# A change to a kernel

A Trainium2 kernel in raw Bass. Each change is traced through the code before it is run; then its result is given, and at the end why.

## The inputs

From the reference program:

~~~python
D_MODEL = 1024
BATCH = 1
SEQ = 512
DEPTH = 2
N_EVEN = (DEPTH + 1) // 2
N_ODD = DEPTH // 2
D_FF = 2816
RMS_EPS = 1e-6
ROPE_THETA = 10000.0
GLA_HEADS = 4
GLA_DK = 64
GLA_DV = 128
GLA_GATE_RANK = 16
GLA_GATE_TAU = 16.0
GLA_CHUNK = 64
POOL_WINDOWS = (2, 4, 8, 16)
POOL_GROUPS = 4
POOL_GROUP_DIM = 128
POOL_DIM = POOL_GROUPS * POOL_GROUP_DIM
ATT_HEADS = 8
ATT_KV_HEADS = 2
ATT_HEAD_DIM = 128
IDX_HEADS = 4
IDX_DIM = 64
TOPK_MAX = 256
Q_BLOCK = 128
EVEN_SIZES = (GLA_HEADS * GLA_DK, GLA_HEADS * GLA_DK, GLA_HEADS * GLA_DV, GLA_HEADS * GLA_DV, GLA_GATE_RANK, POOL_DIM)
EVEN_IN = sum(EVEN_SIZES)
EVEN_SPLITS = tuple(int(s) for s in np.cumsum(EVEN_SIZES)[:-1])
EVEN_MIX = GLA_HEADS * GLA_DV + POOL_DIM
ODD_SIZES = (ATT_HEADS * ATT_HEAD_DIM, ATT_KV_HEADS * ATT_HEAD_DIM, ATT_KV_HEADS * ATT_HEAD_DIM, IDX_HEADS * IDX_DIM, IDX_DIM, IDX_HEADS)
ODD_IN = sum(ODD_SIZES)
ODD_SPLITS = tuple(int(s) for s in np.cumsum(ODD_SIZES)[:-1])
CHUNK = 64
def setup_inputs(seed=0):
    out = dict(first_inputs(seed))
    for name, value in second_inputs(seed + 1).items():
        if name != "x":
            out[name + "_2"] = value
    return out
def setup_inputs(seed=0):
    import zlib
    import numpy as np
    out = dict(_drawn_inputs(seed))
    spreads = {}
    factors = {'ffn1_norm': 3.213,
     'ffn2_norm': 4.175,
     'gla_out_norm': 14.901,
     'pool_scale': 10.645,
     'final_norm': 2.782,
     'ada_b_2': 3.18,
     'a_norm_w_2': 3.113,
     'b_qn_w_2': 8.0,
     'b_kn_w_2': 8.0}
    for name, (base, spread) in spreads.items():
        noise = np.random.default_rng([zlib.crc32(name.encode()), seed]).standard_normal(out[name].shape)
        drawn = base * np.exp(spread * noise) if base else spread * noise
        out[name] = __import__('jax').numpy.asarray(drawn.astype(out[name].dtype))
    for name, factor in factors.items():
        out[name] = (out[name] * factor).astype(out[name].dtype)
    return out
~~~

## The kernel

This version passes the check below. Parts that the changes do not touch are left out, as marked.

~~~python
from contextlib import ExitStack
import concourse.bass as bass
from concourse import mybir
ALU = mybir.AluOpType
ACT = mybir.ActivationFunctionType
AX = mybir.AxisListType
F32 = mybir.dt.float32
F32R = mybir.dt.float32r
I32 = mybir.dt.int32
P = 128
T = 512
D = 1024
# ... lines 13 to 31 left out
FOX_HEADS, FOX_DH = 16, 64
INV_BLOCK = 16
INV_PART = 64
RAW, SPLIT, BANKS = 4, 4, 4
# ... lines 36 to 66 left out
class Steps:
    def __init__(self, sem, names, lead=0):
        self.sem, self.names, self.n, self.lead = sem, list(names), len(names), lead
        self.at = {name: k + 1 + lead for k, name in enumerate(self.names)}
        assert len(self.at) == self.n
        self.next = 0
    def done(self, name):
        assert self.names[self.next % self.n] == name, (name, self.names[self.next % self.n])
        self.next += 1
        return self.sem, 1
    def after(self, name, turn=0):
        return self.sem, turn * self.n + self.at[name]
    def turns_before(self, turn):
        return self.sem, turn * self.n + self.lead
# ... lines 81 to 84 left out
def first_and_second_block(nc, a, out):
    with ExitStack() as ctx:
        def sem(name):
            return ctx.enter_context(nc.semaphore(name))
# ... lines 89 to 108 left out
        sq = [tile(f"sq{k}", 46 + k) for k in range(2)]
# ... lines 110 to 116 left out
        ident, ones, ones64 = sb("ident", P), sb("ones", P), sb("ones64", P)
# ... lines 118 to 129 left out
        eps_c, half_pi, nfox_b, dt_b, neg_a, eps2_c, eps_qk = (small[:, k:k + 1] for k in range(7))
# ... lines 131 to 145 left out
        bank = [ctx.enter_context(nc.psum_tensor(f"bank{k}", [P, T], F32)) for k in range(8)]
# ... lines 147 to 150 left out
        block_done = sem("block_done")
        tile_free = sem("tile_free")
# ... lines 153 to 170 left out
        both_added, three_added, low_added, all_added = (sem(f"{n}_added") for n in ("both", "three", "low", "all"))
# ... lines 172 to 298 left out
        def down_act(act, b0, kts, after, begun=0):
# ... lines 300 to 316 left out
        def down_dve(dve, b0, t0, kts, scale, after=None, begun=0, behind=None):
# ... lines 318 to 443 left out
            def after(k):
                fold_hi(act, gain, k, ready, count0)
                square_act(act, r, k, ready, count0)
            return after
        def fold_dve(dve, gain, run, ready, count0):
            def after(k):
                dve.wait_ge(ready, count0 + k)
                dve.wait_ge(x_hi_done, KT * run + k + 1)
                x = slice(k * T, k * T + T)
                dve.scalar_tensor_tensor(x_lo[:, x], hres[:, x], gain[:, k:k + 1], x_hi[:, x].bitcast(F32),
                                         ALU.mult, ALU.subtract).then_inc(x_ready, 1)
# ... lines 455 to 504 left out
        def ffn_sp(sp, f, wi, wo, behind=None):
            b0, _ = BASE[f"ffn{f}"]
            def own(o, i=0, n=0, raws=0):
# ... lines 508 to 653 left out
        def ffn_dve(dve, f, r, after, first=None, gain=None):
# ... lines 655 to 814 left out
        def seven_pe(pe, f, one):
# ... lines 816 to 842 left out
            pe.sem_inc(block_done, 2 * SEVEN_N)
# ... lines 844 to 848 left out
        def left_act(act, f, n):
# ... lines 850 to 853 left out
            else:
                act.wait_ge(block_done, b - 3 + SPLIT + 1)
            act.activation(w_hi[slot_of(f, 1)][:, RIGHT_H], w_raw[raw_of(b) % RAW][:, LEFT_H], ACT.Copy).then_inc(left_hi, 1)
        def both_act(act, f, n):
# ... lines 858 to 861 left out
            else:
                act.wait_ge(block_done, seven_block(f, 0) - 2 + SPLIT + 1)
            act.activation(w_hi[slot_of(f, 2)][:, LEFT_H], w_both[:], ACT.Copy).then_inc(both_hi, 1)
        def row_act(act, f, n):
# ... lines 866 to 869 left out
            else:
                act.wait_ge(block_done, b - 4 + SPLIT + 1)
            act.activation(w_hi[slot_of(f, 0)][:], w_raw[raw_of(b) % RAW][:], ACT.Copy).then_inc(row_hi, 1)
        def low_act(act, f, n):
# ... lines 874 to 877 left out
            else:
                act.wait_ge(block_done, b - 1 + SPLIT + 1)
# ... lines 880 to 901 left out
        def seven_h_hi(act, f, n):
            act.wait_ge(prod_done, seven_pair(f, n))
            if n == OWN_LAST:
                act.wait_ge(own_lo, 4 * SEVEN.index(f) + 4)
            act.activation(h_hi[:, col(seven_col(SEVEN_AT + n))], prod[(SEVEN_AT + n) % 2][:], ACT.Copy).then_inc(h_hi_done, 1)
        def next_hi(act, f, k):
# ... lines 908 to 911 left out
            act.activation(w_hi[b % SPLIT][:], w_raw[raw_of(b) % RAW][:], ACT.Copy).then_inc(w_hi_done, 1)
        def seven_act(act, f):
# ... lines 914 to 918 left out
            def high(s):
                act.wait_ge(prod_done, pair + s)
                if s == 1:
                    act.wait_ge(own_lo, 4 * SEVEN.index(f) + 3)
# ... lines 923 to 938 left out
            for n in range(SEVEN_N):
                if n + 1 < SEVEN_N:
                    row_act(act, f, n + 1)
                else:
                    act.sem_inc(w_hi_done, 2 * SEVEN_N)
# ... lines 944 to 1010 left out
        def seven_dve(dve, f):
# ... lines 1012 to 1014 left out
            def gate(s):
                o = o0 + 2 * s
                dve.wait_ge(block_done, SPLIT + b0 + o + 1)
                dve.tensor_tensor(gate_s[s][:], bank[(t0 + o) % BANKS][:], rstd[:], ALU.mult).then_inc(tile_free, 1)
            def up(s):
                o = o0 + 2 * s + 1
                dve.wait_ge(block_done, SPLIT + b0 + o + 1)
# ... lines 1022 to 1053 left out
            for n in range(1, SEVEN_N):
# ... lines 1055 to 1063 left out
                else:
                    dve.sem_inc(w_lo_done, 2 * SEVEN_N)
# ... lines 1066 to 1085 left out
            dve.wait_ge(rstd_ones, SEVEN.index(f) + 1)
# ... lines 1087 to 1129 left out
        class Gla:
# ... lines 1131 to 1159 left out
            pool = Steps(sem("gla_pool"), ["ones", "reset"] + [n for g in (3, 2, 1, 0) for n in gla_windows(g)])
# ... lines 1161 to 1179 left out
        def gla_pe(pe, run, r):
            G, s = Gla, Gla.pe
            def project(n, part=None):
                if not part:
                    pe.wait_ge(tile_free, G.t0 + GLA_BLOCKS.index(n) + 1)
                products(pe, gla_block(n), gla_bank(n)[:], x_of(x_hi), x_of(x_lo), range(KT), True, True, part=part, parts=4)
            def v_turned(h):
                pe.wait_ge(*gla_taken(f"v{h}"))
                if h >= 2:
                    pe.wait_ge(*G.act.after(f"vt{h - 2}"))
                for t in range(TT):
                    mm = pe.transpose(bank[4 + h % 2][:, t * P:t * P + P], G.v[h][:, t * P:t * P + P], ident[:])
                mm.then_inc(*s.done(f"vt{h}"))
            def key_values(m):
                pe.wait_ge(*G.act.after(f"vt{2 * m + 1}"))
# ... lines 1195 to 1205 left out
            def scores(h):
                m, r = h // 2, slice(64 * (h % 2), 64 * (h % 2) + 64)
                pe.wait_ge(*(G.dve.after(f"pr{h - 2}") if h >= 2 else G.act.after(f"vt{h + 2}")))
# ... lines 1209 to 1227 left out
            def squares_summed(h):
                pe.wait_ge(*G.act.after(f"sq{h}"))
                pe.wait_ge(*G.dve.after(f"pw{5 - h}" if h >= 2 else f"add1{(6, 5)[h]}"))
                pe.matmul(bank[6 + h % 2][:], ones[:], G.o_sq[h % 2][:], start=True, stop=True).then_inc(*s.done(f"sum{h}"))
# ... lines 1232 to 1301 left out
            def part(q, kts, first, last):
# ... lines 1303 to 1314 left out
                if last:
                    mm.then_inc(block_done, 1)
# ... lines 1317 to 1323 left out
        def gla_act(act, r, after):
# ... lines 1325 to 1330 left out
            for m in range(2):
                gb = par[:, R_GATEB + m:R_GATEB + m + 1]
                act.wait_ge(*G.pe.after(f"z{m}"))
                act.activation(G.zb[m][:], bank[4 + m][:], ACT.Identity, bias=gb).then_inc(*s.done(f"zb{m}"))
                act.activation(G.az[m][:], bank[4 + m][:], ACT.Abs, bias=gb).then_inc(*s.done(f"az{m}"))
            for m in range(2):
                act.wait_ge(*s.after(f"az{m}"))
                act.activation(G.rel[m][:], G.az[m][:], ACT.Exp, scale=-1.0).then_inc(*s.done(f"ez{m}"))
            for m in range(2):
                act.wait_ge(*s.after(f"ez{m}"))
                act.activation(G.az[m][:], G.rel[m][:], ACT.Ln, bias=1.0).then_inc(*s.done(f"lz{m}"))
            split(4)
            for m in range(2):
                tau = 1.0 / GLA_TAU
                act.wait_ge(*G.dve.after(f"rel{m}"))
                act.activation(G.zb[m][:], G.rel[m][:], ACT.Exp, scale=tau).then_inc(*s.done(f"eq{m}"))
                act.activation(G.az[m][:], G.rel[m][:], ACT.Exp, scale=-tau).then_inc(*s.done(f"ek{m}"))
                act.activation(G.e_mid[m], c3(G.cum[m])[:, :, 31], ACT.Exp, scale=tau).then_inc(*s.done(f"e_mid{m}"))
                act.activation(G.e_all[m], c3(G.cum[m])[:, :, 63], ACT.Exp, scale=tau).then_inc(*s.done(f"e_all{m}"))
                act.wait_ge(*G.dve.after(f"end{m}"))
                act.activation(G.e_end[m], G.end[m], ACT.Exp, scale=tau).then_inc(*s.done(f"e_end{m}"))
            split(5)
            split(6)
            def v_copied(h):
                act.wait_ge(*G.pe.after(f"vt{h}"))
                act.activation(gla_v_all[:, :].rearrange("p (t c) -> p t c", c=T)[:, :, h * P:h * P + P],
                               bank[4 + h % 2][:, :].rearrange("p (t c) -> p t c", c=P), ACT.Copy).then_inc(*s.done(f"vt{h}"))
# ... lines 1358 to 1369 left out
            def squares(*heads):
                for h in heads:
# ... lines 1372 to 1374 left out
                    act.activation(G.o_sq[h % 2][:], bank[4 + h % 2][:], ACT.Square).then_inc(*s.done(f"sq{h}"))
                for h in heads:
                    act.activation(G.o_n[h][:], bank[4 + h % 2][:], ACT.Copy, scale=par[:, R_GLAN + h:R_GLAN + h + 1]).then_inc(*s.done(f"oc{h}"))
            def logarithms(*heads):
                for h in heads:
                    act.wait_ge(*G.pe.after(f"sum{h}"))
                    act.activation(G.o_rs[h][:], bank[6 + h % 2][:], ACT.Ln, bias=eps_c, scale=1.0 / P).then_inc(*s.done(f"ln{h}"))
# ... lines 1382 to 1393 left out
            for h in range(4):
                act.wait_ge(*s.after(f"ln{h}"))
                act.activation(G.o_rs[h][:], G.o_rs[h][:], ACT.Exp, scale=-0.5).then_inc(*s.done(f"rs{h}"))
# ... lines 1397 to 1408 left out
        def gla_dve(dve, r, after):
            G, s = Gla, Gla.dve
            def taken(n):
                u = GLA_BLOCKS.index(n)
                split_lo(dve, G.b0 + u + AHEAD)
                dve.wait_ge(block_done, SPLIT + G.b0 + u + 1)
# ... lines 1415 to 1512 left out
            for q in range(KT):
# ... lines 1514 to 1516 left out
                dve.wait_ge(block_done, SPLIT + b + q + 1)
# ... lines 1518 to 1520 left out
        def gla_pool(pool):
            G, s = Gla, Gla.pool
            pool.wait_ge(*gla_taken("a"))
            pool.memset(G.reset[:], 1.0).then_inc(*s.done("ones"))
            pool.wait_ge(*s.after("ones"))
# ... lines 1526 to 1549 left out
        class Dsa:
# ... lines 1551 to 1554 left out
            bias = [tile(f"dsa_bias{t}", 16 + t, dt=F32R) for t in range(TT)]
# ... lines 1556 to 1625 left out
        def dsa_pe(pe, run, r):
# ... lines 1627 to 1631 left out
            def swap(r):
                pe.wait_ge(*dsa_taken(S.ropes.index(r)))
# ... lines 1634 to 1642 left out
            def index(t):
                for h in range(IDX_HEADS):
                    x = slice(64 * (h % 2), 64 * (h % 2) + 64)
                    if t > 1:
                        pe.wait_ge(*S.act.after(f"rl{t - 1}{h}"))
                    pe.matmul(bank[4 + h][:], S.qi[h // 2][x, t * P:t * P + P], S.kk[x, :], start=True, stop=True).then_inc(*s.done(f"is{t}{h}"))
# ... lines 1649 to 1660 left out
            def values_turned():
                for f in range(2):
# ... lines 1663 to 1666 left out
                    mm.then_inc(*s.done(f"vt{f}"))
            def scores(u):
# ... lines 1669 to 1675 left out
                if h == 0:
                    pe.wait_ge(*S.dve.after(f"bias{t}"))
                out = bank[u % 4][:, 0:keys]
                pe.matmul(out, S.q[h][:, t * P:t * P + P], S.k[g][:, 0:keys], start=True, stop=False)
                pe.matmul(out, ident_r[:], S.bias[t][:, 0:keys], start=False, stop=True).then_inc(*H.pe.done(f"s{u}"))
# ... lines 1681 to 1727 left out
        def dsa_act(act, r, after):
# ... lines 1729 to 1731 left out
            def waves(m):
# ... lines 1733 to 1736 left out
                act.activation(S.cos[m][:], S.cos[m][:], ACT.Sin, bias=half_pi, scale=-1.0).then_inc(*s.done(f"cos{m}"))
# ... lines 1738 to 1749 left out
            for d in range(12):
# ... lines 1751 to 1754 left out
                act.wait_ge(block_done, SPLIT + S.b0 + 3 + d + 1)
# ... lines 1756 to 1769 left out
            def values_out(f):
                act.wait_ge(*S.pe.after(f"vt{f}"))
                for t in range(2 * f, 2 * f + 2):
                    act.activation(S.v_tok[:, 2 * t * P:2 * t * P + 2 * P], bank[6 + f][:, (t % 2) * 2 * P:(t % 2) * 2 * P + 2 * P],
                                   ACT.Copy, scale=rs4[:, t:t + 1]).then_inc(*s.done(f"vt{t}"))
# ... lines 1775 to 1798 left out
        def dsa_dve(dve, r, after):
# ... lines 1800 to 1811 left out
            def taken(u, dst):
                split_lo(dve, S.b0 + u + AHEAD)
                dve.wait_ge(block_done, SPLIT + S.b0 + u + 1)
# ... lines 1815 to 1830 left out
            dve.wait_ge(block_done, SPLIT + S.b0 + 1)
            first, own, upper = bank[S.t0 % BANKS], slice(0, 64), slice(64, P)
# ... lines 1833 to 1859 left out
            def largest(n):
# ... lines 1861 to 1864 left out
                else:
                    dve.wait_ge(*s.after(f"bias{t - 1}" if t > 1 else "diag1"))
                dve.max(S.top8, w).then_inc(*s.done(f"top{t}_{k}"))
            def taken_out(n):
# ... lines 1869 to 1872 left out
                if k == DSA_ROUNDS - 1:
                    dve.wait_ge(*s.after(f"out{t}_{k}"))
                    dve.tensor_scalar(S.bias[t][:, 0:dsa_keys(t)], w, TAKEN / 2, NEG, ALU.is_gt, ALU.mult).then_inc(*s.done(f"bias{t}"))
            for d in range(12):
# ... lines 1877 to 1883 left out
                if d == 3:
                    dve.wait_ge(*S.act.after("cos0"))
                    dve.tensor_copy(S.bias[0][:, 0:P], causal_r[:].bitcast(F32)).then_inc(*s.done("bias0"))
# ... lines 1887 to 1954 left out
        class Gdn:
# ... lines 1956 to 1958 left out
            sq, dn_off = ([tile(f"gdn_{n}{h}", k + h) for h in range(2)] for n, k in (("sq", 10), ("dn_off", 12)))
# ... lines 1960 to 1978 left out
            prep_pool = Steps(sem("gdn_prep_pool"), ["gates", "ones", "reset", "zero"])
# ... lines 1980 to 2012 left out
        class GdnNext:
            pe = Steps(sem("gdn_next_pe"), ["sums"])
            act = Steps(sem("gdn_next_act"), ["cw0", "cw1", "cs0", "cw2", "cs1", "sq_q", "sq_k", "cw3", "ss",
# ... lines 2016 to 2025 left out
        class GdnTurn:
            pe = Steps(sem("gdn_pe"), ["kt", "kk", "qk", "vt_0", "vt_1"] + [f"sel{g}" for g in range(4)]
# ... lines 2028 to 2099 left out
        def gdn_pe(pe, run):
# ... lines 2101 to 2107 left out
            def halves(step, *ops):
                pe.sem_inc(G.halves_begun, 1)
# ... lines 2110 to 2126 left out
            def out_tile(at, i, p, q):
# ... lines 2128 to 2131 left out
                for h, n in enumerate(("Oa", "Ob")):
# ... lines 2133 to 2135 left out
                    x, s = slice(q * P, q * P + P), b % SPLIT
# ... lines 2137 to 2139 left out
                    if q == KT - 1:
                        mm.then_inc(block_done, 1)
                if q < KT - 1:
                    mm.then_inc(G.out_done, 1)
            def sums_next(j):
                for u, n in ((0, "q"), (1, "k")):
                    pe.wait_ge(*N.act.after(f"sq_{n}", j))
                    mm = pe.matmul(second(0)[64 * u:64 * u + 64], ones[:, 0:64], G.sq[u][:], start=True, stop=True)
                mm.then_inc(*N.pe.done("sums"))
# ... lines 2149 to 2167 left out
            def turn(j, p, i, at):
# ... lines 2169 to 2191 left out
                four(first(1), kT, G.qT, "qk")
# ... lines 2193 to 2197 left out
                beside("vt")
# ... lines 2199 to 2259 left out
                for h in range(2):
                    act(f"sq_{h}")
                    mm = pe.matmul(first(0)[64 * h:64 * h + 64], ones[:, 0:64], G.W3[h][:], start=True, stop=True)
                mm.then_inc(*H.pe.done("sums"))
                beside("sums")
            gdn_turns(pe, turn)
            at = GdnAt("end")
            def share(q, h, begins):
# ... lines 2268 to 2275 left out
                s = b % SPLIT
# ... lines 2277 to 2281 left out
                if q == KT - 1:
                    mm.then_inc(block_done, 1)
# ... lines 2284 to 2298 left out
        def gdn_act(act, after):
# ... lines 2300 to 2305 left out
            act.activation(G.x[r, :], G.raw[r, :], ACT.Identity, bias=dt_b[r, :]).then_inc(*s.done("x"))
            act.activation(G.ax[r, :], G.raw[r, :], ACT.Abs, bias=dt_b[r, :]).then_inc(*s.done("ax"))
            act.wait_ge(*s.after("ax"))
            act.preload_act_table_set("natural_log_exp_and_others")
            act.activation(G.ex[r, :], G.ax[r, :], ACT.Exp, scale=-1.0).then_inc(*s.done("ex"))
            act.wait_ge(*s.after("ex"))
            act.activation(G.ax[r, :], G.ex[r, :], ACT.Ln, bias=1.0).then_inc(*s.done("ln"))
            act.activation(neg_a[r, :], neg_a[r, :], ACT.Exp).then_inc(*s.done("ea"))
# ... lines 2314 to 2322 left out
            def squares(j, odd, p=None):
                if p is not None:
                    act.wait_ge(*GdnOut.dve.after("lo_1", p))
                for u in range(2):
                    act.wait_ge(*N.act.after(f"cs{u}", j))
                    act.activation(G.sq[u][:], gdn_conv(u, odd)[:], ACT.Square).then_inc(*N.act.done(f"sq_{'qk'[u]}"))
            def sums(j):
                act.wait_ge(*N.pe.after("sums", j))
                act.activation(G.sq[1][:], second(0)[:], ACT.Copy).then_inc(*N.act.done("ss"))
            def roots(j):
                act.wait_ge(*N.act.after("ss", j))
                act.activation(G.sq[0][:], G.sq[1][:], ACT.Ln, bias=eps_qk, scale=scale_qk).then_inc(*N.act.done("ln"))
                a, b = slice(0, 64), slice(64, P)
                act.wait_ge(*N.act.after("ln", j))
                act.activation(G.sq[1][a, :], G.sq[0][b, :], ACT.Exp, scale=-0.5)
                act.activation(G.sq[1][b, :], G.sq[0][b, :], ACT.Exp, scale=-0.5).then_inc(*N.act.done("rs_k"))
                act.wait_ge(*N.act.after("rs_k", j))
                act.activation(G.sq[0][b, :], G.sq[0][a, :], ACT.Exp, scale=-0.5).then_inc(*N.act.done("half_q"))
                act.wait_ge(*N.act.after("half_q", j))
                act.activation(G.sq[0][a, :], G.sq[0][a, :], ACT.Exp, scale=-0.5).then_inc(*N.act.done("rs_q"))
            def gate_rows(j):
                act.wait_ge(G.gb_loaded, j * 32 + 32)
                for h in range(2):
                    act.activation(G.eg_row[h][:], G.gb[h][:], ACT.Exp).then_inc(*N.act.done(f"eg_{h}"))
            def decays(j):
                for h in range(2):
                    act.wait_ge(*N.pool.after(f"db_{h}", j))
                    act.activation(G.dec[h][:], G.dec[h][:], ACT.Exp).then_inc(*N.act.done(f"dec_{h}"))
# ... lines 2351 to 2356 left out
            act.activation(G.eg, G.g, ACT.Exp).then_inc(*s.done("eg"))
# ... lines 2358 to 2364 left out
            sums(0)
# ... lines 2366 to 2368 left out
            act.activation(G.egl, first(0)[:, 0:64], ACT.Exp).then_inc(*s.done("egl"))
# ... lines 2370 to 2373 left out
            act.activation(G.kd, G.diff, ACT.Exp).then_inc(*s.done("kd"))
            for u in (2, 3):
                silu(u, 0, front, 0)
            def spread_roots(p, O):
                a, b, own = slice(0, 64), slice(64, P), (0 if O is GdnEnd else p)
                act.wait_ge(*H.pe.after("sums", p))
                act.activation(G.W5[0][:], first(0)[:], ACT.Ln, bias=eps_c, scale=1.0 / P).then_inc(*O.act.done("ln"))
                act.wait_ge(*O.act.after("ln", own))
                act.activation(G.W5[1][a, :], G.W5[0][b, :], ACT.Exp, scale=-0.5)
                act.activation(G.W5[1][b, :], G.W5[0][b, :], ACT.Exp, scale=-0.5).then_inc(*O.act.done("rs_1"))
                act.wait_ge(*O.act.after("rs_1", own))
                act.activation(G.W5[0][b, :], G.W5[0][a, :], ACT.Exp, scale=-0.5).then_inc(*O.act.done("half_0"))
            def first_root(p, O):
                a, own = slice(0, 64), (0 if O is GdnEnd else p)
                act.wait_ge(*O.act.after("half_0", own))
                act.activation(G.W5[0][a, :], G.W5[0][a, :], ACT.Exp, scale=-0.5).then_inc(*O.act.done("rs_0"))
            def inverse_roots(p):
                O = GdnOut
# ... lines 2392 to 2397 left out
            def high(p):
                for h in range(2):
                    act.wait_ge(*GdnOut.dve.after(f"o_{h}", p))
                    act.activation(G.o_hi[h][:], G.sq[h][:], ACT.Copy).then_inc(*GdnOut.act.done(f"hi_{h}"))
            def turn(j, p, i, at):
                pe, dve, pool, own = ((lambda n, S=S: act.wait_ge(*S.after(n, j))) for S in (H.pe, H.dve, H.pool, H.act))
# ... lines 2404 to 2454 left out
                if more:
                    sums(j + 1)
# ... lines 2457 to 2476 left out
                for h in range(2):
                    pe(f"o{TT - 1}_{h}")
                    run(f"sq_{h}", G.W3[h][:], second(h)[:], ACT.Square)
                for h in range(2):
                    if more:
                        act.wait_ge(*N.pool.after("n_q", j + 1))
                    run(f"oc_{h}", G.sq[h][:], second(h)[:], ACT.Copy, scale=par[:, R_GDNN:R_GDNN + 1])
# ... lines 2484 to 2488 left out
            def end_hi(h):
                act.wait_ge(*E.dve.after(f"o_{h}"))
                act.activation(G.o_hi[h][:], G.sq[h][:], ACT.Copy).then_inc(*E.act.done(f"hi_{h}"))
# ... lines 2492 to 2500 left out
        def gdn_dve(dve):
# ... lines 2502 to 2523 left out
            def scaled_gates():
                for h in range(2):
                    dve.wait_ge(*H.act.after(f"oc_{h}", p))
                    dve.wait_ge(*last.taken(f"z{h}", 0))
                    dve.tensor_tensor(G.sq[h][:], G.sq[h][:], G.zs[h][:], ALU.mult).then_inc(*E.dve.done(f"z_{h}"))
            def share_low(h):
                dve.wait_ge(*E.act.after(f"hi_{h}"))
                dve.tensor_tensor(G.o_lo[h][:], G.sq[h][:], G.o_hi[h][:].bitcast(F32), ALU.subtract).then_inc(*E.dve.done(f"lo_{h}"))
            def scaled_share(h):
                dve.wait_ge(*E.act.after(f"rs_{h}"))
                dve.wait_ge(*E.dve.after(f"z_{h}"))
                dve.tensor_tensor(G.sq[h][:], G.sq[h][:], G.W5[h][:], ALU.mult).then_inc(*E.dve.done(f"o_{h}"))
# ... lines 2536 to 2572 left out
            def normed(p):
                for h in (1, 0):
                    dve.wait_ge(*GdnOut.act.after(f"rs_{h}", p))
                    dve.wait_ge(*H.act.after(f"oc_{h}", p))
                    dve.tensor_tensor(G.sq[h][:], G.sq[h][:], G.W5[h][:], ALU.mult).then_inc(*GdnOut.dve.done(f"on_{h}"))
            def gated(p, gates):
                for h in range(2):
                    dve.wait_ge(*GdnOut.dve.after(f"on_{h}", p))
                    dve.wait_ge(*gates[h])
                    dve.tensor_tensor(G.sq[h][:], G.sq[h][:], G.zs[h][:], ALU.mult).then_inc(*GdnOut.dve.done(f"o_{h}"))
            def low(p):
                for h in range(2):
                    dve.wait_ge(*GdnOut.act.after(f"hi_{h}", p))
                    dve.tensor_tensor(G.o_lo[h][:], G.sq[h][:], G.o_hi[h][:].bitcast(F32), ALU.subtract).then_inc(*GdnOut.dve.done(f"lo_{h}"))
            def turn(j, p, i, at):
                pe, act, pool, own = ((lambda n, S=S: dve.wait_ge(*S.after(n, j))) for S in (H.pe, H.act, H.pool, H.dve))
                odd, more = 1 - gdn_odd(at), at.kind != "last"
                def done(step):
                    return H.dve.done(step)
# ... lines 2592 to 2606 left out
                for h in range(2):
                    own(f"m_{h}")
# ... lines 2609 to 2613 left out
                for h in range(2):
                    pe("qk")
                    dve.wait_ge(*N.act.after(f"dec_{h}", j))
                    tt(f"at_{h}", G.attnT[h][:], first(1)[:], G.dec[h][:], ALU.mult)
                for k in range(GDN_STEPS):
# ... lines 2619 to 2622 left out
                    if k:
                        own(f"tb{k - 1}")
# ... lines 2625 to 2627 left out
                    own(f"ta{k}")
                    tt(f"tb{k}", G.inv[:, :, k + 1:INV_BLOCK], G.inv[:, :, k + 1:INV_BLOCK], G.tmp[:, :, 0:n], ALU.add)
                own(f"tb{GDN_STEPS - 1}")
# ... lines 2631 to 2633 left out
                own("P")
# ... lines 2635 to 2657 left out
                own("hb")
# ... lines 2659 to 2673 left out
                for t in range(TT):
# ... lines 2675 to 2688 left out
                    for h in range(2):
# ... lines 2690 to 2693 left out
                        if t:
                            own(f"s{t - 1}_{h}")
# ... lines 2696 to 2713 left out
        def gdn_pool(pool):
# ... lines 2715 to 2717 left out
            pool.memset(G.reset[:], 1.0).then_inc(*s.done("ones"))
            pool.wait_ge(*s.after("ones"))
# ... lines 2720 to 2722 left out
            def front(j, odd):
# ... lines 2724 to 2729 left out
                for u, n in ((1, "k"), (0, "q")):
                    x = gdn_conv(u, odd)
                    pool.wait_ge(*N.act.after(f"rs_{n}", j))
                    pool.tensor_tensor(x[:], x[:], G.sq[u][:], ALU.mult).then_inc(*N.pool.done(f"n_{n}"))
# ... lines 2734 to 2742 left out
            def turn(j, p, i, at):
# ... lines 2744 to 2754 left out
                tt("eye", G.inv[:, :, :], eye16[:, :].rearrange("p (c i) -> p c i", c=1).to_broadcast(by_chunk),
                   ones[:, 0:1].rearrange("p (c i) -> p c i", c=1).to_broadcast(by_chunk), ALU.mult)
# ... lines 2757 to 2760 left out
                    dve("PT" if p is None else "vb")
                    front(j + 1, 1 - gdn_odd(at))
            gdn_turns(pool, turn)
        class Fox:
            b0, t0 = BASE["fox"]
            f, x, ax, ex, all_ones, cum = (tile(f"fox_{n}", 38 + k if k < 4 else 31 + k) for k, n in enumerate(("f", "x", "ax", "ex", "all_ones", "cum")))
            hi48, c_parts = tile("fox_hi48", 37, dt=F32R), tile("fox_c_parts", 45, dt=F32R)
            q2, q3, k2, k3 = ([tile(f"fox_{n}_{h}", 8 + 2 * k + h, dt=F32R) for h in range(2)] for k, n in enumerate(("q2", "q3", "k2", "k3")))
            q, k, v = (tile(f"fox_{n}", 16 + t) for t, n in enumerate(("q", "k", "v")))
            z, v_tok = [tile(f"fox_z{m}", 19 + m) for m in range(2)], [tile(f"fox_v_tok{m}", (21, 30)[m]) for m in range(2)]
            sq, sd = ([tile(f"fox_{n}{k}", t + k) for k in range(2)] for n, t in (("sq", 31), ("sd", 33)))
            p_all, pT = [tile(f"fox_p{h}", 36 + 3 * h, 3) for h in range(2)], [tile(f"fox_pT{k}", t) for k, t in enumerate((42, 43, 47, 35, 44))]
            gated = tile("fox_gated", 46)
            act = Steps(sem("fox_act"), ["x", "ax", "ex", "ln", "high", "own_high"])
# ... lines 2775 to 2782 stand in the diff
        class FoxTurn:
            units = range(2 * TT)
            pe = Steps(sem("fox_turn_pe"), [f"s{u}" for u in units] + [f"t{u}" for u in units] + ["v"])
            act = Steps(sem("fox_turn_act"), [f"ex{u}" for u in units] + [n for u in units for n in [f"pc{u}"] + ["zs"] * (u == 5)] + ["hi"], 2 * 8 + 2)
            dve = Steps(sem("fox_turn_dve"), [n for u in units for n in [f"mx{u}", f"nm{u}"] + [f"ri{u - 1}"] * (u > 0)] + ["ri7", "ga", "lo"], 1)
            pool = Steps(sem("fox_turn_pool"), [f"pn{u}" for u in units])
        FOX_EARLY = AHEAD
        FOX_W, FOX_PAIRS = FOX_HEADS * FOX_DH, FOX_HEADS // 2
        def fox_turns(eng, body):
            with eng.Fori(0, FOX_PAIRS // 2 - 1) as i:
                for m in range(2):
                    body(i * 2 + m, i, m, False)
            for m in range(2):
                body(FOX_PAIRS - 2 + m, FOX_PAIRS // 2 - 1, m, m == 1)
        def fox_block(m, u):
            return Fox.b0 + 1 + 4 * m + u
        def fox_bank(m, u):
            return bank[(Fox.t0 + 1 + 4 * m + u) % BANKS]
        def fox_taken(m, u, i):
            return tile_free, BANKS + Fox.t0 + 1 + 4 * m + u + 1 + i * 8
# ... lines 2803 to 2811 left out
            return Fox.pT[k][:, c:c + T - b * P]
        def fox_rows(h):
            return slice(64 * h, 64 * h + 64), slice(64 - 64 * h, P - 64 * h)
        def fox_sp(sp):
            w, b0 = a["b_w_in_2"][0], Fox.b0
            wf = weight_cols(w, slice(4 * FOX_W, 4 * FOX_W + FOX_HEADS))
            load_parts(sp, b0, 2, tuple((wf, (c, c + FOX_HEADS)) for c in (0, 32, 64, 96)))
            with sp.Fori(0, FOX_PAIRS // 2) as i:
                for m in range(2):
                    for u in range(4):
                        load(sp, fox_block(m, u), weight_cols(w, bass.ds(i * (2 * P) + (u * FOX_W + m * P), P)), i, 8)
            down_sp(sp, a["b_w_out_2"][0], b0 + FOX_P, KT)
        def fox_next_pe(pe, n, j, m, i):
            F, N = Fox, FoxNext
            k, part = divmod(n, 4)
# ... lines 2827 to 2836 stand in the diff
                    mm = pe.transpose(fox_bank(m, 2)[:, t * P:t * P + P], F.v[:, t * P:t * P + P], ident[:])
# ... lines 2838 to 2855 stand in the diff
                    act.wait_ge(*scored)
                for h in range(2):
                    r = fox_rows(h)[0]
                    act.activation(F.q2[h][r, :], F.q[r, :], ACT.Copy).then_inc(*N.act.done(f"q2_{h}"))
                for h in range(2):
                    r, other = fox_rows(h)
                    act.activation(F.q2[h][other, :], F.q[r, :], ACT.Copy).then_inc(*N.act.done(f"qq_{h}"))
            if n == 13:
                act.wait_ge(*N.dve.after("n_k", j))
                for h in range(2):
                    r = fox_rows(h)[0]
                    act.activation(F.k2[h][r, :], F.k[r, :], ACT.Copy).then_inc(*N.act.done(f"k2_{h}"))
            if n == 15:
                act.wait_ge(*N.pe.after("vt", j))
                act.activation(F.v_tok[m % 2][:], fox_bank(m, 2)[:], ACT.Copy).then_inc(*N.act.done("vt"))
        def fox_next_dve(dve, n, j, m, i, scored):
            F, N = Fox, FoxNext
            def take(k, dst):
                dve.wait_ge(block_done, SPLIT + fox_block(m, k) + 1 + i * 8)
                dve.tensor_copy(dst[:], fox_bank(m, k)[:]).then_inc(tile_free, 1)
            def normed(k, x, row):
                n = "qk"[k]
                dve.wait_ge(*N.act.after(f"rs_{n}", j))
                dve.scalar_tensor_tensor(x[:], x[:], par[:, row:row + 1], F.sd[k][:], ALU.mult, ALU.mult).then_inc(*N.dve.done(f"n_{n}"))
            if n % 4 == 1:
                split_lo(dve, fox_block(m, n // 4) + AHEAD, i, 8)
            if n == 4:
                take(0, F.q)
            if n == 8:
                take(1, F.k)
            if n == 9:
                normed(0, F.q, R_QN)
            if n == 10:
                if scored:
                    dve.wait_ge(*scored)
                for h in range(2):
                    other = fox_rows(h)[1]
                    dve.tensor_scalar(F.k3[h][other, :], F.c_parts[other, :].bitcast(F32), fox_pick[other, bass.ds(j * 2 + h, 1)], None,
                                      ALU.mult).then_inc(*N.dve.done(f"cs_{h}"))
            if n == 11:
                for h in range(2):
                    r = fox_rows(h)[0]
                    dve.wait_ge(*N.act.after(f"q2_{h}", j))
                    dve.tensor_tensor(F.q3[h][r, :], F.q[r, :], F.q2[h][r, :].bitcast(F32), ALU.subtract).then_inc(*N.dve.done(f"ql_{h}"))
            if n == 12:
                take(2, F.v)
                normed(1, F.k, R_KN)
            if n == 14:
                for h in range(2):
                    r, other = fox_rows(h)
                    dve.wait_ge(*N.act.after(f"k2_{h}", j))
                    dve.tensor_tensor(F.k2[h][other, :], F.k[r, :], F.k2[h][r, :].bitcast(F32), ALU.subtract).then_inc(*N.dve.done(f"kl_{h}"))
            if n == 15:
                take(3, F.z[m % 2])
        def fox_next_pool(pool, j):
            F, N = Fox, FoxNext
            for h in range(2):
                r = fox_rows(h)[0]
                pool.wait_ge(*N.act.after(f"k2_{h}", j))
                pool.tensor_tensor(F.k3[h][r, :], F.k2[h][r, :].bitcast(F32), ones[r, 0:1].to_broadcast([64, T]), ALU.mult).then_inc(*N.pool.done(f"k3_{h}"))
        def fox_pe(pe, run):
# ... lines 2917 to 2920 left out
            for n in range(4, 16):
                fox_next_pe(pe, n, 0, 0, 0)
            def turn(j, i, m, last):
                def scores(u):
                    h, t = divmod(u, TT)
                    out, keys, x = bank[4 + u % 2], fox_keys(u), slice(t * P, t * P + P)
                    if u == 0:
                        pe.wait_ge(*N.dve.after("kl_1", j))
                        pe.wait_ge(*N.pool.after("k3_1", j))
                        pe.wait_ge(*N.act.after("vt", j))
# ... lines 2931 to 2950 left out
                for n in range(16):
                    if not last:
                        fox_next_pe(pe, n, j + 1, m + 1, i)
# ... lines 2954 to 2961 left out
            def output(q, kts):
                b, out = F.b0 + FOX_P + q, bank[(F.t0 + FOX_P + q) % BANKS]
                for kt in kts:
# ... lines 2965 to 2970 left out
                    pe.matmul(out[:], w_hi[b % SPLIT][:, w], h_hi[:, x], start=kt == 0, stop=False)
                    pe.matmul(out[:], w_hi[b % SPLIT][:, w], h_lo[:, x], start=False, stop=False)
                    mm = pe.matmul(out[:], w_lo[b % SPLIT][:, w], h_hi[:, x], start=False, stop=kt == KT - 1)
                if kts[-1] == KT - 1:
                    mm.then_inc(block_done, 1)
# ... lines 2976 to 2982 left out
        def fox_act(act, after):
            F, N, H, s = Fox, FoxNext, FoxTurn, Fox.act
            act.sem_inc(H.act.sem, H.act.lead)
            project_act(act, F.b0, 1)
            act.preload_act_table_set("natural_log_exp_and_others")
            def forget():
                r = slice(0, P)
                act.wait_ge(tile_free, BANKS + F.t0 + 1)
                act.activation(F.x[r, :], F.f[r, :], ACT.Identity, bias=nfox_b[r, :]).then_inc(*s.done("x"))
                act.activation(F.ax[r, :], F.f[r, :], ACT.Abs, bias=nfox_b[r, :]).then_inc(*s.done("ax"))
                act.wait_ge(*s.after("ax"))
                act.activation(F.ex[r, :], F.ax[r, :], ACT.Exp, scale=-1.0).then_inc(*s.done("ex"))
                act.wait_ge(*s.after("ex"))
                act.activation(F.ax[r, :], F.ex[r, :], ACT.Ln, bias=1.0).then_inc(*s.done("ln"))
            def sums():
                act.wait_ge(*F.dve.after("cum"))
                act.activation(F.c_parts[:], F.cum[:], ACT.Copy, scale=-(FOX_DH ** 0.5)).then_inc(*s.done("high"))
                act.activation(F.hi48[:], F.cum[:], ACT.Copy, scale=-(FOX_DH ** 0.5)).then_inc(*s.done("own_high"))
            for n in range(16):
                fox_next_act(act, n, 0, 0, 0, None)
                if n == 5:
                    forget()
                if n == 9:
                    sums()
            def turn(j, i, m, last):
                act.preload_act_table_set("natural_log_exp_and_others")
                for n in range(16):
                    if not last and n < 8:
                        fox_next_act(act, n, j + 1, m + 1, i, H.pe.after("s7", j))
                    if n < 8:
                        act.wait_ge(*H.dve.after(f"nm{n}", j))
                        act.activation(fox_p(n), bank[4 + n % 2][:, 0:fox_keys(n)], ACT.Exp, bias=nmax[:, n:n + 1],
                                       scale=FOX_DH ** -0.5, accum_out=rowsum[:, n:n + 1]).then_inc(*H.act.done(f"ex{n}"))
                    else:
# ... lines 3017 to 3020 left out
                        if not last:
                            fox_next_act(act, n, j + 1, m + 1, i, H.pe.after("s7", j))
                        if last and u == 2:
                            split_hi(act, F.b0 + FOX_P + AHEAD)
                        if u == 5:
                            act.wait_ge(*fox_taken(m, 3, i))
# ... lines 3027 to 3031 left out
        def fox_dve(dve, after):
# ... lines 3033 to 3035 left out
            dve.sem_inc(H.dve.sem, 1)
            for n in range(16):
                fox_next_dve(dve, n, 0, 0, 0, None)
                if n == 8:
# ... lines 3040 to 3042 left out
                    dve.wait_ge(*F.pool.after("ones"))
                    dve.tensor_tensor_scan(F.cum[r, :], F.all_ones[r, :], F.x[r, :], 0.0, ALU.mult, ALU.add).then_inc(*s.done("cum"))
                if n == 9:
                    for h in range(2):
                        other = fox_rows(h)[1]
                        one = ones[other, 0:1].to_broadcast([64, T])
                        fill = dve.tensor_tensor(F.q3[h][other, :], one, one, ALU.mult)
                    fill.then_inc(*s.done("ones"))
                    dve.wait_ge(*F.act.after("own_high"))
                    for q in (32, 96):
                        low = dve.scalar_tensor_tensor(F.c_parts[q:q + 32, :], F.cum[q:q + 32, :], -(FOX_DH ** 0.5), F.hi48[q:q + 32, :].bitcast(F32),
# ... lines 3054 to 3056 left out
            def turn(j, i, m, last):
# ... lines 3058 to 3064 left out
                for n in range(16):
                    if n < 8:
# ... lines 3067 to 3069 left out
                        dve.tensor_scalar(nmax[:, n:n + 1], rowsum[:, n:n + 1], -FOX_DH ** -0.5, None, ALU.mult).then_inc(*H.dve.done(f"nm{n}"))
# ... lines 3071 to 3081 left out
        def fox_pool(pool):
            F, H = Fox, FoxTurn
            pool.wait_ge(tile_free, resid("gdn") + KT - 1)
            pool.memset(F.all_ones[:], 1.0).then_inc(*F.pool.done("ones"))
# ... lines 3086 to 3146 left out
        def start_pool(pool):
# ... lines 3148 to 3157 left out
            pool.sem_inc(rows_zeroed, 1)
# ... lines 3159 to 3161 left out
            step(pool.memset(ones[:], 1.0))
# ... lines 3163 to 3167 left out
            for t, v in ((ones64, 0.0), (swap128, 0.0), (swap64, 0.0), (not_above, 0.0),
                         (in_block, 1.0), (off_block, 1.0)):
                step(pool.memset(t[:], v))
            for r in (slice(0, 64), slice(64, P)):
                step(pool.memset(ones64[r, r], 1.0))
# ... lines 3173 to 3196 left out
        def start_pe(pe):
            pe.sem_inc(block_done, SPLIT)
# ... lines 3199 to 3225 left out
        def start_dve(dve):
            dve.sem_inc(w_lo_done, RAW)
            dve.sem_inc(tile_free, BANKS)
            dve.sem_inc(ada_added, 1)
            dve.sem_inc(ada_summed, 4)
            dve.sem_inc(ada_taken, 2)
            dve.wait_ge(rows_zeroed, 1)
            dve.memset(eps_c, EPS)
# ... lines 3234 to 3255 left out
        def constants_dve(dve):
            dve.wait_ge(consts_made, consts_total[1])
            dve.tensor_copy(ident_r[:], ident[:])
            dve.tensor_copy(ones_r[:], ones[:])
# ... lines 3260 to 3273 left out
        def end_act(act, r):
            gain = par[:, R_FINAL2:R_FINAL2 + KT]
            def after(k):
                if k == KT - 1:
                    act.activation(small[:, 72 + r % 8:73 + r % 8], eps_c, ACT.Sqrt)
                act.wait_ge(tile_free, resid("fox") + k)
                x = slice(k * T, k * T + T)
                if k == KT - 1:
                    square_act(act, r, k, tile_free, resid("fox"))
                act.activation(y_T[:, x], hres[:, x], ACT.Copy, scale=gain[:, k:k + 1]).then_inc(out_normed, 1)
                if k < KT - 1:
                    square_act(act, r, k, tile_free, resid("fox"))
# ... lines 3286 to 3429 left out
~~~

## The check

Each version is built for the chip and then run in the instruction-level simulator with its race detector on. The run must end, and the outputs must be finite and agree with the reference within bounds. A version can fail by a data race, a semaphore race, a deadlock, NaN or inf, wrong values, a read of memory that it has not written, or a refusal by the build. The simulator fills memory that was never written with NaN and refuses most reads of bytes that still belong to an earlier tile.

## Change 1, to the kernel above

~~~diff
--- before.py
+++ after.py
@@ -2775,8 +2775,8 @@
             dve = Steps(sem("fox_dve"), ["log_f", "cum", "ones", "parts"])
             pool = Steps(sem("fox_pool"), ["ones"])
         class FoxNext:
-            pe = Steps(sem("fox_next_pe"), ["sum_q", "sum_k", "vt"])
-            act = Steps(sem("fox_next_act"), ["sq_q", "ln_q", "rs_q", "sq_k", "q2_0", "q2_1", "qq_0", "qq_1", "ln_k", "rs_k", "k2_0", "k2_1", "vt"])
+            pe = Steps(sem("fox_next_pe"), ["sums", "vt"])
+            act = Steps(sem("fox_next_act"), ["sq_q", "sq_k", "ln_0", "ln_1", "rs_q", "q2_0", "q2_1", "qq_0", "qq_1", "rs_k", "k2_0", "k2_1", "vt"])
             dve = Steps(sem("fox_next_dve"), ["n_q", "cs_0", "cs_1", "ql_0", "ql_1", "n_k", "kl_0", "kl_1"])
             pool = Steps(sem("fox_next_pool"), ["k3_0", "k3_1"])
         FOX_UNITS = 2 * TT
@@ -2827,10 +2827,14 @@
             if part == 0:
                 pe.wait_ge(tile_free, F.t0 + 1 + 4 * m + k + 1 + i * 8)
             products(pe, fox_block(m, k), fox_bank(m, k)[:], x_of(x_hi), x_of(x_lo), range(KT), True, True, i, 8, part, 4)
-            if n in (7, 11):
-                k = (7, 11).index(n)
-                pe.wait_ge(*N.act.after(f"sq_{'qk'[k]}", j))
-                pe.matmul(fox_bank(m, k)[:], ones64[:], F.sq[k][:], start=True, stop=True).then_inc(*N.pe.done(f"sum_{'qk'[k]}"))
+            if n == 8:
+                pe.wait_ge(*fox_taken(m, 1, i))
+                pe.wait_ge(*N.act.after("sq_k", j))
+                for k in range(2):
+                    for h in range(2):
+                        own, other = fox_rows(h)
+                        mm = pe.matmul(fox_bank(m, h)[other if k else own, :], ones[own, 0:64], F.sq[k][own, :], start=True, stop=True)
+                mm.then_inc(*N.pe.done("sums"))
             if n == 14:
                 pe.wait_ge(*fox_taken(m, 2, i))
                 for t in range(TT):
@@ -2838,18 +2842,25 @@
                 mm.then_inc(*N.pe.done("vt"))
         def fox_next_act(act, n, j, m, i, scored):
             F, N = Fox, FoxNext
+            if n == 8:
+                act.wait_ge(*N.pe.after("sums", j))
+                for h in range(2):
+                    act.activation(F.sq[h][:], fox_bank(m, h)[:], ACT.Ln, bias=eps_c, scale=1.0 / FOX_DH).then_inc(*N.act.done(f"ln_{h}"))
             if n % 4 == 0:
                 split_hi(act, fox_block(m, n // 4) + AHEAD, i, 8)
-            if n in (5, 9):
-                k = (5, 9).index(n)
-                act.wait_ge(*fox_taken(m, k, i))
-                act.activation(F.sq[k][:], (F.q, F.k)[k][:], ACT.Square).then_inc(*N.act.done(f"sq_{'qk'[k]}"))
-            if n in (8, 11):
-                k = (8, 11).index(n)
-                act.wait_ge(*N.pe.after(f"sum_{'qk'[k]}", j))
-                act.activation(F.sd[k][:], fox_bank(m, k)[:], ACT.Ln, bias=eps_c, scale=1.0 / FOX_DH).then_inc(*N.act.done(f"ln_{'qk'[k]}"))
-                act.wait_ge(*N.act.after(f"ln_{'qk'[k]}", j))
-                act.activation(F.sd[k][:], F.sd[k][:], ACT.Exp, scale=-0.5).then_inc(*N.act.done(f"rs_{'qk'[k]}"))
+            if n == 5:
+                act.wait_ge(*fox_taken(m, 0, i))
+                act.activation(F.sq[0][:], F.q[:], ACT.Square).then_inc(*N.act.done("sq_q"))
+            if n == 7:
+                act.wait_ge(block_done, SPLIT + fox_block(m, 1) + 1 + i * 8)
+                act.activation(F.sq[1][:], fox_bank(m, 1)[:], ACT.Square).then_inc(*N.act.done("sq_k"))
+            if n in (9, 11):
+                k = (9, 11).index(n)
+                act.wait_ge(*N.act.after("ln_1", j))
+                for h in range(2):
+                    own, other = fox_rows(h)
+                    root = act.activation(F.sd[k][own, :], F.sq[h][other if k else own, :], ACT.Exp, scale=-0.5)
+                root.then_inc(*N.act.done(f"rs_{'qk'[k]}"))
             if n == 10:
                 act.wait_ge(*N.dve.after("n_q", j))
                 if scored:
~~~

### Trace

1. Hunks.
- Hunk 1: `FoxNext.pe` becomes ["sums","vt"], 2 a turn. `FoxNext.act` is reordered, still 13 names.
- Hunk 2: the two `ones64` matmuls at n=7 and n=11 go. Four matmuls at n=8 write 64-partition halves of `fox_bank(m,0)` and `fox_bank(m,1)` from `ones[own,0:64]` and `F.sq[k][own,:]`.
- Hunk 3: both Ln run at n=8 into `F.sq[h]`. `sq_k` moves to n=7 and reads PSUM `fox_bank(m,1)` in place of `F.k`. The Exp runs by halves at n=9 and n=11 into `F.sd[k]`.

2. Step order and counts. ScalarE issues sq_q (n=5), sq_k (7), ln_0, ln_1 (8), rs_q (9), q2/qq (10), rs_k (11), k2 (13), vt (15). That matches the list, so the assert in `done` holds. Positions: sq_k 2, ln_1 4, rs_q 5, rs_k 10, vt 13. For j=3 the wait on sq_k is 41; for j=7 it is 93. PE: "sums" is 1, 7, 15 for j=0, 3, 7, and "vt" is one more. No printed line still names `sum_q`, `ln_q` or `ln_k`.

3. Banks. `fox_bank(m,u)` is `bank[(t0+1+4m+u) % 4]`, the same four banks for every m. Call them B0 to B3: q, k, v, z. The score banks 4 and 5 are separate.

4. Values. `fox_rows(0)` gives own 0:64, other 64:128; h=1 is the reverse. The four matmuls:
- k=0,h=0: B0[0:64] gets the q sum of head 0, operands on rows 0:64.
- k=0,h=1: B1[64:128] gets the q sum of head 1, rows 64:128.
- k=1,h=0: B0[64:128] gets the k sum of head 0, rows 0:64.
- k=1,h=1: B1[0:64] gets the k sum of head 1, rows 64:128.

After Ln, `sq[h]` holds q of head h on own rows and k of head h on other rows. The Exp writes `sd[0][own]` from `sq[h][own]` and `sd[1][own]` from `sq[h][other]`. Both match what the block-diagonal `ones64` gave. All 128 rows of both banks and both `sd` tiles are written, so nothing unwritten is read.

5. Row tiles in one bank. Does any bank take writes from two row tiles? The Trainium skill, page "PSUM — Partial Sum Buffer", says different row tiles must not write one bank together, while column tiles may. Of these four matmuls, those into B0 read only rows 0:64 and those into B1 only rows 64:128. Each `start=True` clears bits on its own two quadrants and nothing accumulates. Starts are at 0 or 64, operands are fp32, outputs are 512 columns. A single `then_inc` on the last matmul suffices: the Trainium skill, page "TensorE: Matmul & The Clock Gate", says matmuls start and complete in program order.

6. PE overwriting B0 and B1 at n=8. `fox_taken(m,1,i)` covers DVE's `take(1)` and, by count, `take(0)`. The wait on "sq_k" covers ScalarE's read of B1 and the earlier write of `sq[0]`. Both banks are free when the sums are written. The removed waits (sq_q, sq_k) are thereby replaced.

7. Ln into `F.sq[h]`. The "sums" wait covers PE's reads of `sq` and, through PE's wait, both Squares. The Exp waits for "ln_1". In the next turn, sq_q and sq_k overwrite `sq`, last read by rs_k at position 10. PE's `scores(0)` waits "vt" of j (position 13), and block k=1 of j+1 follows it on PE, so sq_k is covered through `block_done`. For sq_q, `take(0)` of j+1 follows DVE's `normed(1)` of j, which waited on rs_k. That closes it.

8. `F.sd[k]` against `normed`. The Exp of j+1 waits on ln_1, hence "sums", hence `fox_taken(m,1,i)` of j+1, a DVE increment later than n_q and n_k of j. The readers still wait `rs_q` and `rs_k`. Bank reuse by the next projection: PE's "vt" wait of step 7 lies beyond both Ln reads for block k=1. For block k=0, `tile_free` needs `take(0)` only, but PE's n=14 wait `fox_taken(m,2,i)` needs DVE's n=12, after its n=9 wait on rs_q, which followed ln_1. B0 is safe there.

9. The moved read `sq_k`. The new lines are `act.wait_ge(block_done, SPLIT + fox_block(m, 1) + 1 + i * 8)` and then the Square of `fox_bank(m, 1)[:]`. DVE's `take(1, F.k)` has `dve.wait_ge(block_done, SPLIT + fox_block(m, k) + 1 + i * 8)` and then `tensor_copy` from `fox_bank(m, 1)[:]`. The semaphore and value are identical: SPLIT+b0+3 for j=0, SPLIT+b0+7 for j=1, SPLIT+b0+31 for j=7. Both read all 128 partitions of B1. The removed wait `fox_taken(m, 1, i)` was what kept ScalarE away until DVE had finished, and the old Square read SBUF.

10. Does anything order those two reads? In the prologue, DVE runs `split_lo` at n=5, then nothing at n=6 and n=7, then `take(1)` at n=8. Its wait on ScalarE's "ln" from `forget()` sits after `fox_next_dve` in that trip, in left-out lines, and "ln" precedes sq_k anyway. ScalarE between n=5 and n=7 waits only on `tile_free` values for block 0 and for `F.f`. No DVE wait names "sq_k", and no ScalarE wait before the Square names `fox_taken(m,1,i)`. Both engines are parked on one `block_done` value and are released together. The PSUM page cited in step 5 states that ScalarE and VectorE reading one bank and quadrant at once raise a collision, read against read included. This is a bank conflict at j=0.

11. Inside the turns. ScalarE issues sq_k at the start of n=7, after ex6 and before ex7. DVE's `take(1)` at n=8 follows nm7. The lines that place `fox_next_dve` and the waits of mx7 are left out, so no order can be shown for those trips. The prologue conflict does not depend on them.

12. Deadlock? In the prologue, PE at n=8 needs `take(1)` and sq_k, which need only block 1. ScalarE's Ln at n=8 now precedes `split_hi` for block 2+AHEAD. PE's `products` at n=8 uses block 2, split AHEAD blocks earlier, so it does not wait on that split as long as AHEAD is at least 1; its value is left out. DVE's `split_lo` at n=9 follows `take(1)`. In the turns, ScalarE at n=7 needs PE's part n=7 of block 1, issued before PE's own turn work of that n. The placement of "s7" and the transposes is left out. PE's n=8 wait needs `take(1)`, behind nm7, which needs s7; ScalarE's n=8 call comes after left-out lines 3017 to 3020 (the pc copy). If pc0 waits on a transpose issued at PE's n=8 after the sums, PE still does not wait on pc0 for the sums. No cycle shows in the printed lines.

13. Weighing. Values, tile positions, counts and SBUF hazards close in steps 2 to 8. A hang is not shown, and its deciding lines in the turns lie after the prologue. The first fault is step 10: the ScalarE Square and the VectorE `take(1)` both read B1, released by the same `block_done` value, with no order between them on any schedule of the first pair. The forecast is a PSUM bank conflict reported as a data race.

Verdict before the run: it fails with a data race (chance of passing: 22 in 100).

### Result

The version failed with a data race.

~~~text
PsumBankConflict: PSUM bank conflict (core 0): Activation READ(bank3) and the earlier DVE READ(bank3) both use PSUM bank 3, partitions 0-31, and nothing orders them: the earlier instruction is DVE instruction #2234 and engine Activation is only synchronized with DVE instructions through #2232.
Prior Instruction I-12160 : DVE TensorCopy wait:S[block_done]>=392 out=[dt.float32@fox_k_265_set:[[512, 128], [1, 512]]] in=[dt.float32@bank3_set:[[512, 128], [1, 512]]]  update:S[tile_free]++1
Current Instruction I-6902 : ACT Activation wait:S[block_done]>=392 out=[dt.float32@fox_sq1_272_set:[[512, 128], [1, 512]]] in=[dt.float32@bank3_set:[[512, 128], [1, 512]], 0, 1, 0] func=ActivationFunctionType.Square  update:S[fox_next_act]++1
~~~

## Trying a fix

Step 10 found it: the ScalarE `Square` for `sq_k` and the DVE `tensor_copy` of `take(1, F.k)` both read bank 3 on `block_done` >= 392, and ScalarE is synchronized only through DVE instruction #2232, not #2234. A repair must order the two reads.

~~~diff
--- before.py
+++ after.py
@@ -2894,4 +2894,5 @@
                 take(0, F.q)
             if n == 8:
+                dve.wait_ge(*N.act.after("sq_k", j))
                 take(1, F.k)
             if n == 9:
~~~

DVE now reads the bank only after `sq_k`, for every pair. The wait counts 13j + 2, and the next increment, `ln_0`, follows `sums` and hence this copy, so no uncounted increment races. ScalarE issues the Square at n=7, before `ex7`, so it should need nothing from DVE's n=8. The reverse order would risk a cycle through `ri7`. The left-out turn lines and a hazard that the first fault hid remain the risk. Chance of passing: 80 in 100.

The patched version passed the check.

The run confirms that the added wait removes the reported conflict and that no fault shows behind it; the patched version was not run on a chip. The patch cures the fault: the copy starts once the Square has completed. It gives up the overlap of those two reads and keeps the whole change. The risk of a cycle through `ri7` in the reverse order rests on left-out turn lines and was not run. The try's "A repair must order the two reads" is too strict: squaring the SBUF copy `F.k` again, after `fox_taken(m, 1, i)`, would leave the bank no second reader at that point, but with the Square left at n=7 it would run the same risk of a cycle through `ri7`.

## Why change 1 failed

The deciding rule is in the Trainium skill, page "PSUM — Partial Sum Buffer": two engines on one bank and quadrant at once collide, read against read included. Before the change ScalarE squared the SBUF copy `F.k` after `fox_taken(m, k, i)`, and read the bank only after PE's sum, which waited on that Square. By that page a chip is harmed whenever the two reads overlap: it raises the collision error and colliding readers mostly get wrong data.

The trace in hindsight. The forecast was right; steps 9 and 10 decided it. Step 10 is false in "waits only on `tile_free` values": `forget()` also waits on ScalarE's own "ax" and "ex" counts. Those waits do not involve DVE, so the conclusion stands. Step 10's "at j=0" is likely; the message does not name j. Steps 10, 11 and 12 rested on left-out lines and the unprinted AHEAD. The patched version keeps the same ScalarE order, so that order does not hang the simulator with the added wait.

To carry over. When a change moves a ScalarE read from an SBUF copy to the PSUM bank it was copied from, list every access by another engine, read or write, to the same bank and quadrant, and check that each is ordered with the new read by a wait on completion, directly or through other engines. A shared wait on the producer's semaphore does not order two readers.
